# A change to a kernel

A Trainium2 kernel in raw Bass. Each change is traced through the code before it is run; then its result is given, and at the end why.

## The inputs

From the reference program:

~~~python
D_MODEL = 1024
BATCH = 1
SEQ = 128
DEPTH = 2
DEC_BATCH = 1
DEC_SEQ = 1024
PAST_LEN = 256
GRID_W = 64
D_HY = 512
HY_ORDER = 2
HY_EMB = 33
HY_FFN = 64
HY_FAST_DECAY = 0.3
HY_SLOW_DECAY = 1.5
HY_TARGET = 1e-2
AT_HEADS = 4
AT_DH = 64
AT_DV = 2 * AT_DH
D_AT = AT_HEADS * AT_DV
Q_BLOCK = 128
ROPE_BASE = 10000.0
D_PL = 512
POOL_WINDOWS = (2, 4, 8, 16)
POOL_GC = D_PL // 4
N_BRANCH = 3
NORM_EPS = 1e-6
IN_SPLITS = (3 * D_HY, D_HY, AT_HEADS * 2 * AT_DH, AT_HEADS * 2 * AT_DH, AT_HEADS * AT_DV, D_AT, D_PL, D_PL, N_BRANCH * D_MODEL)
D_IN = 3 * D_HY + D_HY + 2 * AT_HEADS * 2 * AT_DH + AT_HEADS * AT_DV + D_AT + 2 * D_PL + N_BRANCH * D_MODEL
kernel_name = "hybrid_hyena_diffattn_pool_dit_step"
F32 = jnp.float32
_drawn_inputs = setup_inputs
def setup_inputs(seed: int = 0) -> dict:
    key = jax.random.key(seed)
    ks = iter(jax.random.split(key, 40))
    def nrm(shape, s):
        return jax.random.normal(next(ks), shape, F32) * s
    D = D_MODEL
    return {
        'x_prompt': nrm((BATCH, SEQ, D), 1.0),
        'x_sample': nrm((DEC_BATCH, DEC_SEQ, D), 1.0),
        'cache_k': nrm((DEC_BATCH, DEPTH, PAST_LEN, AT_HEADS, 2, AT_DH), 1.0),
        'cache_v': nrm((DEC_BATCH, DEPTH, PAST_LEN, AT_HEADS, AT_DV), 1.0),
        'c': nrm((DEC_BATCH, D), 1.0),
        'c_ctx': nrm((D,), 1.0),
        'norm_g': 1.0 + nrm((DEPTH, D), 0.05),
        'w_ada': nrm((DEPTH, D, 3 * D), 0.5 * D ** -0.5),
        'b_ada': nrm((DEPTH, 3 * D), 0.02),
        'w_in': nrm((DEPTH, D, D_IN), D ** -0.5),
        'hy_conv_w': nrm((DEPTH, 3, 3 * D_HY), 0.5),
        'hy_conv_b': nrm((DEPTH, 3 * D_HY), 0.02),
        'hy_f_w1': nrm((DEPTH, HY_EMB, HY_FFN), HY_EMB ** -0.5),
        'hy_f_b1': nrm((DEPTH, HY_FFN), 0.1),
        'hy_f_w2': nrm((DEPTH, HY_FFN, HY_FFN), HY_FFN ** -0.5),
        'hy_f_b2': nrm((DEPTH, HY_FFN), 0.1),
        'hy_f_w3': nrm((DEPTH, HY_FFN, 2 * HY_ORDER * D_HY), HY_FFN ** -0.5),
        'hy_freq': 1.0 + nrm((DEPTH, 2, HY_FFN), 0.1),
        'hy_bias': nrm((DEPTH, HY_ORDER, D_HY), 0.5),
        'q_norm_g': 1.0 + nrm((DEPTH, AT_DH), 0.05),
        'k_norm_g': 1.0 + nrm((DEPTH, AT_DH), 0.05),
        'lam_q': nrm((DEPTH, 2, AT_DH), 0.1),
        'lam_k': nrm((DEPTH, 2, AT_DH), 0.1),
        'subln_g': 1.0 + nrm((DEPTH, AT_DV), 0.05),
        'pool_w': nrm((DEPTH, 4, POOL_GC, POOL_GC), POOL_GC ** -0.5),
        'pool_scale': 1.0 + nrm((DEPTH, D_PL), 0.1),
        'w_hy_o': nrm((DEPTH, D_HY, D), D_HY ** -0.5),
        'w_at_o': nrm((DEPTH, D_AT, D), D_AT ** -0.5),
        'w_pl_o': nrm((DEPTH, D_PL, D), D_PL ** -0.5),
        'w_out': nrm((DEPTH, D, D), D ** -0.5),
    }
def setup_inputs(seed=0):
    import zlib
    import numpy as np
    out = dict(_drawn_inputs(seed))
    spreads = {}
    factors = {'cache_k': 4.847,
     'cache_v': 4.224,
     'hy_conv_b': 31.905,
     'hy_f_w1': 9.304,
     'hy_f_b1': 24.27,
     'hy_f_w2': 9.015,
     'hy_f_b2': 23.571,
     'hy_f_w3': 10.3,
     'hy_freq': 23.27,
     'q_norm_g': 8.0,
     'lam_q': 8.0,
     'lam_k': 8.0,
     'subln_g': 8.0,
     'pool_scale': 3.858}
    for name, (base, spread) in spreads.items():
        noise = np.random.default_rng([zlib.crc32(name.encode()), seed]).standard_normal(out[name].shape)
        drawn = base * np.exp(spread * noise) if base else spread * noise
        out[name] = __import__('jax').numpy.asarray(drawn.astype(out[name].dtype))
    for name, factor in factors.items():
        out[name] = (out[name] * factor).astype(out[name].dtype)
    return out
~~~

## The kernel

This version passes the check below. Parts that the changes do not touch are left out, as marked.

~~~python
import math
from contextlib import ExitStack, contextmanager
import numpy as np
import concourse.bass as bass
from concourse import mybir
ALU = mybir.AluOpType
ACT = mybir.ActivationFunctionType
AX_X = mybir.AxisListType.X
F32 = mybir.dt.float32
F32R = mybir.dt.float32r
P = 128
D_MODEL = 1024
DEPTH = 2
TS = 1024
TP = 128
NT = TS + TP
PAST = 256
# ... lines 18 to 22 left out
DV = 128
# ... lines 24 to 31 left out
KEYS = TS + PAST
QT = TS // P
# ... lines 34 to 86 left out
def project(pe, outs, wh, wl, xh, xl, kt, ready=None, at=lambda k: k):
    for k in range(kt):
        if ready is not None:
            ready(k)
        for n, (w, x) in enumerate(((wh, xh), (wh, xl), (wl, xh))):
# ... lines 92 to 97 left out
def build(nc, A, O):
    with ExitStack() as top:
# ... lines 100 to 103 left out
        ps = top.enter_context(nc.psum_tensor("ps", [P, 8, 512], F32))
# ... lines 105 to 107 left out
        ones = keep("ones", [P, P])
# ... lines 109 to 121 left out
        with phase(nc, "start") as ph:
            s_in = ph.sem("in")
            with nc.Block() as block:
                @block.sync
                def _(sp):
                    sp.dma_start(ident[:], A["ident"]).then_inc(s_in, 16)
                    sp.dma_start(ones[:], A["ones"]).then_inc(s_in, 16)
# ... lines 129 to 132 left out
        filters(nc, A, ps, modn, cond_kept, ident, ones, sums, x_state, H_dram, Hp_dram, hinv, split)
        with nc.Fori(0, DEPTH) as l, nc.sbuf_tensor("low", [P, CT, NT], F32) as low, \
# ... lines 135 to 137 left out
            with ExitStack() as hctx:
# ... lines 139 to 145 left out
                with ExitStack() as qctx:
# ... lines 147 to 149 left out
                    with nc.sbuf_tensor("w_raw1", [P, KD, P], F32) as raw1:
                        keys_values(nc, A, O, l, ps, par, pr, modn, mod, ident, ones, sums, x_state, hh, hl, low, qraw, kraw,
                                    craw, (fraw, raw1), fwh, fwl, lam, gain, qk, vrows)
                    attention(nc, A, O, l, ps, pr, ident, ones, qk, vrows, mix, hh, hl, low, qraw, kraw, craw, fraw, fwh,
# ... lines 154 to 156 left out
            with ExitStack() as hctx:
# ... lines 158 to 164 left out
                output(nc, A, O, l, ps, mod, merged, hh, hl, wo, woh, wol, ones, sums, x_state)
# ... lines 166 to 175 left out
def filters(nc, A, ps, modn, cond_kept, ident, ones, sums, x_state, H_dram, Hp_dram, hinv, split):
    NU, NS = UNITS_F, TILES_F
# ... lines 178 to 180 left out
    with phase(nc, "fspec") as ph:
# ... lines 182 to 187 left out
        both = ph.sb("both", [P, CT, 2, NT])
# ... lines 189 to 209 left out
        S = {n: ph.sem(n) for n in names}
# ... lines 211 to 240 left out
        with nc.Block() as block:
            @block.sync
            def _(sp):
# ... lines 244 to 292 left out
                def store_spectrum(m):
# ... lines 294 to 298 left out
                    elif t % 2 == 0:
# ... lines 300 to 302 left out
                sp.dma_start(condb, A["cond"].to_broadcast([P, 2, D_MODEL])).then_inc(S["cond"], 16)
# ... lines 304 to 342 left out
                for n in range(NU):
                    if n + 1 < NU:
                        load_w3(n + 1)
                    for s in range(NS):
# ... lines 347 to 351 left out
                        elif m + 2 < NU * NS:
# ... lines 353 to 373 left out
            def _(pe):
# ... lines 375 to 449 left out
                for i in range(NT // P):
                    last = pe.matmul(ps[:, 5, i:i + 1], xs[0][:, i * P:(i + 1) * P], ones[:, 0:1], start=True, stop=True)
# ... lines 452 to 472 left out
            def _(dve):
# ... lines 474 to 511 left out
                def folds(n, ct, f):
# ... lines 513 to 516 left out
                    elif q == 0:
# ... lines 518 to 615 left out
            def _(pool):
                def both_of(n, ct):
# ... lines 618 to 629 left out
                    elif ct < 3:
                        pool.wait_ge(S["lo"], 1)
                    t = taps[:, u % 2]
                    pool.tensor_tensor(both[:, ct, 0], t[:, 0], t[:, 1], ALU.add).then_inc(S["both"], 1)
                    pool.tensor_tensor(both[:, ct, 1], t[:, 0], t[:, 1], ALU.subtract).then_inc(S["both"], 1)
# ... lines 635 to 729 left out
def keys_values(nc, A, O, l, ps, par, pr, modn, mod, ident, ones, sums, x_state, hh, hl, low, qraw, kraw, craw, raws,
                fwh, fwl, lam, gain, qk, vrows):
    TT = NT // P
    NQ = 2 * HEADS
    CACHE_T = PAST // P
    with phase(nc, "qkv") as ph:
# ... lines 736 to 741 left out
        mean = ph.sb("mean", [P, TT])
        root = ph.sb("root", [P, TT])
# ... lines 744 to 750 left out
        sq, by_cos, turned, swapped, rstd = qraw[:, 0], qraw[:, 1], kraw[:, 0], kraw[:, 1], kraw[:, 0]
        cos, sin, rot = low[:, 0], low[:, 1], low[:, 2:4]
        names = ("par", "w0", "w1", "in", "wv", "cos", "sin", "sw", "mean", "root", "spr", "rstd", "fac", "z", "hf", "nhi", "nlo",
                 "hi", "lo", "mm", "ev", "sum", "rt", "rc", "wide", "sp6", "spread", "bycos", "turn", "added", "qr", "st0", "st1",
                 "wvh", "wvl", "vmm", "vev", "vst0", "vst1", "dve", "gains", "lam", "lps", "lexp", "q")
        S = {n: ph.sem(n) for n in names}
# ... lines 757 to 767 left out
        with nc.Block() as block:
# ... lines 769 to 837 left out
            def _(pe):
                pe.wait_ge(S["root"], 1)
                for n in range(TT):
                    last = pe.matmul(ps[:, n // 3, (n % 3) * P:(n % 3 + 1) * P], root[:, n:n + 1].to_broadcast([P, P]),
# ... lines 842 to 885 left out
                def squares(t):
# ... lines 887 to 891 left out
                    for n in range(TT):
                        last = pe.matmul(ps[:, 6, 2 * n:2 * n + 2], sq[:, n * P:(n + 1) * P], pairs[:, 0:P:DH],
# ... lines 894 to 913 left out
                for t in range(2, TT):
                    for half in range(2):
                        value(t, half)
                    if t == 4:
                        pe.wait_ge(S["qr"], NQ)
                        pe.wait_ge(S["lam"], 1)
                        pe.matmul(ps[:, 7, 0:2], ones[0:DH, :], lam[0:DH, 0:2], start=True, stop=True
                                  ).then_inc(S["lps"], 1)
            @block.scalar
            def _(act):
# ... lines 924 to 936 left out
                def evict(t):
# ... lines 938 to 945 left out
                    nc.scalar.activation(three(sq), banks(b)[:, :, 0:CH], ACT.Square).then_inc(S["ev"], 1)
# ... lines 947 to 950 left out
                def widen(t):
# ... lines 952 to 954 left out
                    nc.scalar.copy(wide[:].rearrange("p (n c) -> p n c", c=DH),
                                   roots[:].unsqueeze(2).to_broadcast([P, 2 * TT, DH])).then_inc(S["wide"], 1)
# ... lines 957 to 996 left out
            def _(pool):
# ... lines 998 to 1001 left out
                pool.wait_ge(S["mean"], 1)
                pool.tensor_tensor(root[:], mean[:], power[:].to_broadcast([P, TT]), ALU.pow).then_inc(S["root"], 1)
# ... lines 1004 to 1015 left out
            def _(dve):
                chain = Chain(dve, S["dve"])
                chain(dve.memset(power[:], -0.5))
                dve.tensor_scalar(mean[:], sums[:], 1.0 / D_MODEL, EPS, ALU.mult, ALU.add).then_inc(S["mean"], 1)
# ... lines 1020 to 1026 left out
                dve.tensor_scalar(gains[:, 0:HEADS], pr("q_g").to_broadcast([P, HEADS]), DH ** -0.5, None, ALU.mult
                                  ).then_inc(S["gains"], 1)
                dve.tensor_copy(gains[:, HEADS:NQ], pr("k_g").to_broadcast([P, HEADS])).then_inc(S["gains"], 1)
# ... lines 1030 to 1078 left out
def mixers_in(nc, A, l, ps, pr, mod, modn, cond_kept, hh, hl, v, aux, fold, fraw, fwh, fwl, mix):
    with phase(nc, "mixin") as ph:
# ... lines 1081 to 1094 left out
        S = {n: ph.sem(n) for n in names}
# ... lines 1096 to 1108 left out
        with nc.Block() as block:
# ... lines 1110 to 1211 left out
            def _(act):
# ... lines 1213 to 1257 left out
                for t in range(T_END):
# ... lines 1259 to 1262 left out
                    elif t < T_Z:
# ... lines 1264 to 1352 left out
def long_conv(nc, A, l, ps, ident, v, fold, mix, H_dram, Hp_dram, hinv, tables):
    NS, NB, Q = 32, 28, FOLD // 2
    with phase(nc, "conv") as ph:
# ... lines 1356 to 1373 left out
        S = {n: ph.sem(n) for n in names}
        s_h, s_d = (S["h0"], S["h1"]), (S["d0"], S["d1"], S["d2"], S["d3"])
        KT = (0, 2, 1, 3)
# ... lines 1377 to 1391 left out
        with nc.Block() as block:
            @block.sync
            def _(sp):
                def matrix(o, s):
                    if s >= 4:
                        sp.wait_ge(S["mm"], NB * o + s - 3)
                    elif o:
# ... lines 1399 to 1442 left out
            def _(pe):
# ... lines 1444 to 1455 left out
                def forward(o, p):
                    i, base = p % 4, 16 * (p // 4)
                    for n, b in enumerate(parts(p)):
                        s = (0 if p < 4 else 12) + 2 * i + n
                        if p < 4:
# ... lines 1461 to 1464 left out
                            elif i == 1:
# ... lines 1466 to 1468 left out
                        else:
# ... lines 1470 to 1473 left out
                            elif i == 1:
# ... lines 1475 to 1483 left out
                def back(o, s, cts, first, last_one):
# ... lines 1485 to 1487 left out
                    elif s < 24:
                        slot, base = 2 * (s - 20), Y(o)
                        pe.wait_ge(S["zl"], 16 * o + 8 + 2 * (s - 20) + 1)
                    elif s < 28:
# ... lines 1492 to 1666 left out
                    multiplied(o, 6)
                    spectrum_low(o, 5)
                    multiplied(o, 7)
                    spectrum_low(o, 6)
                    spectrum_low(o, 7)
                    dve.wait_ge(S["pev"], o + 1)
                    dve.wait_ge(S["x"], 16 * o + 16)
                    for ct in range(CT):
                        dve.wait_ge(S["evS"], CT * o + ct + 1)
                        for cols, part in ((slice(0, FOLD), fold[:, 0, ct, :]),
                                           (slice(FOLD, TS), fold[:, 0, ct, ::-1]),
                                           (slice(TS, NT), xp[:, ct * P:(ct + 1) * P])):
                            dve.scalar_tensor_tensor(out=v[:, ct, cols], in0=v[:, ct, cols], scalar=bias[:, o, ct:ct + 1],
                                                     in1=part, op0=ALU.mult, op1=ALU.add).then_inc(S["vb"], 1)
                        dve.wait_ge(S["vb"], 3 * (CT * o + ct) + 3)
                        dve.tensor_tensor(v[:, ct], v[:, ct], x[:, ct], ALU.mult).then_inc(S["xv"], 1)
                    dve.wait_ge(S["xv"], CT * (o + 1))
                    dve.wait_ge(S["zl"], 16 * o + 16)
                    dve.wait_ge(S["ninv"], 1)
                    for ct in range(CT):
                        dve.wait_ge(S["T"], CT * o + ct + 1)
                        bank = ps[:, X(o) + ct, :]
                        dve.scalar_tensor_tensor(out=odd[:, ct, 0:FOLD], in0=bank, scalar=inv[:, o, 2 * ct:2 * ct + 1],
                                                 in1=x[:, ct, 0:FOLD], op0=ALU.mult, op1=ALU.mult)
                        dve.scalar_tensor_tensor(out=odd[:, ct, FOLD:TS], in0=bank[:, ::-1],
                                                 scalar=ninv[:, o, 2 * ct:2 * ct + 1], in1=x[:, ct, FOLD:TS], op0=ALU.mult,
                                                 op1=ALU.mult).then_inc(S["odd"], 1)
                        dve.wait_ge(S["odd"], CT * o + ct + 1)
                        dve.tensor_tensor(v[:, ct, 0:TS], v[:, ct, 0:TS], odd[:, ct], ALU.add).then_inc(S["yd"], 1)
                        if o == 0:
                            dve.wait_ge(S["yd"], ct + 1)
                            halves(dve, fold[:, :, ct], v[:, ct], S["fold"])
def halves(dve, dst, src, sem):
    Q = FOLD // 2
    for arr, op in enumerate((ALU.add, ALU.subtract)):
        dve.tensor_tensor(dst[:, arr, ..., 0:Q], src[..., 0:Q], src[..., TS - 1:TS - 1 - Q:-1], op).then_inc(sem, 1)
        dve.tensor_tensor(dst[:, arr, ..., Q:FOLD], src[..., FOLD - 1:Q - 1:-1], src[..., FOLD:FOLD + Q], op).then_inc(sem, 1)
def attention(nc, A, O, l, ps, pr, ident, ones, qk, vrows, mix, hh, hl, low, qraw, kraw, craw, fraw, fwh, fwl,
              lam, gain, gates, tables):
    NKEY = KEYS + TP
    CACHE_T = PAST // P
    KT, VT = KEYS // P, NKEY // P
    G = 2
    UNITS = [(u, u * P, 0, KEYS) for u in range(QT)] + [(QT, TS, KEYS, TP)]
# ... lines 1711 to 1717 stand in the diff
        kh = ph.sb("kh", [P, 2, NKEY], F32R)
        kl = ph.sb("kl", [P, 2, NKEY], F32R)
        vh = ph.sb("vh", [P, VT, P], F32R)
        vl = ph.sb("vl", [P, VT, P], F32R)
        wh = ph.sb("wh", [P, 3, KT, P], F32R)
        wl = ph.sb("wl", [P, 3, KT, P], F32R)
        fout = ph.sb("fout", [P, 2, CH])
        nmax = ph.sb("nmax", [P, 2])
        total = ph.sb("total", [P, 2, 2])
        ratio = ph.sb("ratio", [P, 2])
        zeps = ph.sb("zeps", [P, QT + 1])
        nk = ph.sb("nk", [P, P])
        mean = ph.sb("mean", [P, G])
        root = ph.sb("root", [P, G])
        power = ph.sb("power", [P, 1])
        spare = low[:].rearrange("p c n -> p (c n)")
        prob0 = spare[:, 0:2 * KEYS].rearrange("p (a n) -> p a n", a=2)
        prob1 = spare[:, 2 * KEYS:3 * KEYS]
        og, sq, y = (spare[:, 3 * KEYS + i * G * P:3 * KEYS + (i + 1) * G * P] for i in range(3))
        names = ("q", "v", "ctr", "kh", "kc", "kl", "kl1", "qh", "ql", "ql1", "cl", "vh", "vl", "nk", "nkst",
                 "s", "max", "exp", "w", "tr", "wh", "wl", "pv", "o", "sum", "mean", "rt", "bc", "y",
                 "st", "dve", "fw", "fhi", "flo", "fmm", "fev", "fst0", "fst1", "tab")
        S = {n: ph.sem(n) for n in names}
        s_fst = (S["fst0"], S["fst1"])
        fills = {u: [(a, min(4, n // P - a)) for a in range(0, n // P, 4)] for u, _, _, n in UNITS}
        F_OF, f_all = {}, 0
        for u, *_ in UNITS:
            F_OF[u] = f_all
            f_all += len(fills[u])
        NU, NPV, NX = len(UNITS), QT // G + 1, 2 * len(UNITS)
        NLOAD = 16 * (8 + 2 * CACHE_T)
        flat = ps[:].rearrange("p b n -> p (b n)")
        keys_turned = ps[:, 4, 0:2 * CACHE_T * P].rearrange("p (c n) -> p c n", c=2)
        new_turned = ps[:, 5, 0:P]
        STEP_CHUNKS = {0: (0, 1), 1: (2, 3), 2: (4, 5), 3: (6,), 4: (7, 8), 5: (9,), 6: (10, 11), 7: (12,), 8: (13, 14),
                       9: (15, 16, 17)}
        PV_OF = {2 * g + 3: g for g in range(3)}
        SUMS_OF = {2 * g + 4: g for g in range(3)}
        SPREAD_OF = {2 * g + 5: g for g in range(2)}
        def members(g):
            us = (QT,) if g == NPV - 1 else (2 * g, 2 * g + 1)
# ... lines 1759 to 1766 stand in the diff
            with eng.Fori(0, HEADS - 1) as h:
                body(h, False)
            body(HEADS - 1, True)
        with nc.Block() as block:
            @block.sync
            def _(sp):
                def load(h):
                    for t, dst in enumerate((qraw, kraw)):
                        for c in range(2):
                            for d in range(2):
                                sp.dma_start(dst[d * DH:(d + 1) * DH, c], qk[t, h][c * DH:(c + 1) * DH, :]
                                             ).then_inc(S["q"], 16)
                    hc = bass.ds(h * P, P)
                    for t in range(CACHE_T):
                        src = A["cache_k"][l, t * P:(t + 1) * P, hc].rearrange("p (c n) -> p c n", c=2)
                        for d in range(2):
                            sp.dma_start(craw[:, t, :, d], src).then_inc(S["q"], 16)
                def load_values(h):
                    hc = bass.ds(h * P, P)
                    sp.dma_start(vraw[:, 0:QT], vrows[0:QT, :, hc].rearrange("t p c -> p t c")).then_inc(S["v"], 16)
                    sp.dma_start(vraw[:, QT:KT], A["cache_v"][l, :, hc].rearrange("(t p) c -> p t c", p=P)
                                 ).then_inc(S["v"], 16)
                    sp.dma_start(vraw[:, KT], vrows[QT, :, hc]).then_inc(S["v"], 16)
                def store_gate(h, c):
                    sp.wait_ge(S["fev"], NCH * h + c + 2)
                    n = c % 3
                    sp.dma_start(gates[TILES_H * h + c // 3][:, n * CH:(n + 1) * CH], fout[:, c % 2]
                                 ).then_inc(s_fst[c % 2], 16)
                def store_y(h, g):
                    sp.wait_ge(S["y"], NPV * h + g + 2)
                    us = members(g)
                    if us == (2 * g, 2 * g + 1):
                        sp.dma_start(mix[5, h][:, us[0] * P:(us[0] + 2) * P], y).then_inc(S["st"], 32)
                    elif len(us) == 2:
                        for i, u in enumerate(us):
                            sp.dma_start(mix[5, h][:, u * P:(u + 1) * P], y[:, i * P:(i + 1) * P]).then_inc(S["st"], 16)
                    else:
                        sp.dma_start(mix[5, h][:, TS:NT], y[:, 0:P]).then_inc(S["st"], 32)
                def body(h, last):
                    sp.wait_ge(S["ql"], h + 1)
                    sp.wait_ge(S["ql1"], h + 1)
                    sp.wait_ge(S["kl"], h + 1)
                    sp.wait_ge(S["kl1"], h + 1)
                    sp.wait_ge(S["cl"], h + 1)
# ... lines 1811 to 1813 left out
                    for u in range(NU + 1):
                        cs = STEP_CHUNKS[u]
                        if 1 <= u < NU:
                            sp.dma_start(tables[N_TAB * h + u - 1], A["dft_conv"][N_TAB * h + u - 1]).then_inc(S["tab"], 16)
                        if u == NU:
                            store_y(h, 2)
                            store_gate(h, cs[0])
                            store_y(h, 3)
                            store_gate(h, cs[1])
                            store_gate(h, cs[2])
                            store_y(h, 4)
                        else:
                            for c in cs:
                                store_gate(h, c)
                            if u in SPREAD_OF:
                                store_y(h, SPREAD_OF[u])
                        if u == 2 and not last:
                            sp.wait_ge(S["vl"], h + 1)
                            load(h + 1)
                heads(sp, body)
                sp.wait_ge(S["st"], 32 * (NPV * HEADS + 1))
                sp.wait_ge(S["nkst"], 16 * (HEADS + 1))
                for b in range(2):
                    sp.wait_ge(s_fst[b], 16 * (NCH * HEADS // 2 + 1))
                sp.wait_ge(S["fw"], 16 * (N_BRANCH * KD + 2))
                sp.wait_ge(S["tab"], 16 * N_TAB * HEADS)
            @block.tensor
            def _(pe):
                def turn_keys(h):
                    pe.wait_ge(S["q"], NLOAD * h + 16)
                    for c in range(2):
                        for t in range(CACHE_T):
                            pe.transpose(keys_turned[:, c, t * P:(t + 1) * P],
                                         craw[:, t, c].rearrange("p d n -> p (d n)"), ident[:])
                    for c in range(2):
                        last = pe.transpose(new_turned[:, c * DH:(c + 1) * DH], kraw[0:DH, c, TS:NT], ident[0:DH, 0:DH])
                    last.then_inc(S["ctr"], 1)
                def gate(h, c, half):
                    q, j = NCH * h + c, c // 3
                    if half == 0:
                        if c % 3 == 0:
                            pe.wait_ge(S["flo"], TILES_H * h + j + 1)
                        pe.wait_ge(S["fev"], q + 1)
                        pe.wait_ge(S["o"], NPV * h + (c > 6) + (c > 9) + (c > 12) + 1)
                    for k in range(half * KD // 2, (half + 1) * KD // 2):
                        for n, (w, x) in enumerate(((fwh, hh), (fwh, hl), (fwl, hh))):
                            last = pe.matmul(ps[:, X_BANK, 0:CH], w[:, j % 2, k, :], x[:, k, (c % 3) * CH:(c % 3 + 1) * CH],
                                             start=(k == 0 and n == 0), stop=(k == KD - 1 and n == 2))
                    if half == 1:
                        last.then_inc(S["fmm"], 1)
                def pieces(u):
                    n = UNITS[u][3]
                    return [(at, min(512, n - at)) for at in range(0, n, 512)]
                def high_keys(h, u, c):
                    _, q0, k0, _ = UNITS[u]
                    if u == 0 and c == 0:
                        pe.wait_ge(S["ql"], h + 1)
                        pe.wait_ge(S["ql1"], h + 1)
                        pe.wait_ge(S["kl"], h + 1)
                        pe.wait_ge(S["kl1"], h + 1)
                        pe.wait_ge(S["cl"], h + 1)
                        pe.wait_ge(S["y"], NPV * h + 1)
                    elif u == 0:
                        pe.wait_ge(S["nk"], h + 1)
                    pe.wait_ge(S["exp"], NX * h + 2 * u + c + 1)
                    for at, width in pieces(u):
                        pe.matmul(flat[:, 1536 * c + at:1536 * c + at + width], qs[:, c, q0:q0 + P],
                                  kh[:, c, k0 + at:k0 + at + width], start=True, stop=False)
                def low_keys(h, *maps):
                    lists = [pieces(u) for u, _ in maps]
                    n = max(len(p) for p in lists)
                    for i in range(n):
                        for (u, c), p in zip(maps, lists):
                            k = i - (n - len(p))
                            if k < 0:
                                continue
                            (at, width), (_, q0, k0, _), rows = p[k], UNITS[u], slice(c * DH, (c + 1) * DH)
                            last = pe.matmul(flat[:, 1536 * c + at:1536 * c + at + width], qs[rows, c, q0:q0 + P],
                                             kl[rows, c, k0 + at:k0 + at + width], start=False, stop=True)
                            if k == len(p) - 1:
                                last.then_inc(S["s"], 1)
# ... lines 1895 to 1906 stand in the diff
                        last = pe.transpose(ps[:, T_BANK, q * P:(q + 1) * P],
                                            prob0[:, u % 2, (at + q) * P:(at + q + 1) * P], ident[:])
                    last.then_inc(S["tr"], 1)
                def with_v(h, g):
                    v0, kt = (KT, 1) if g == NPV - 1 else (0, KT)
                    us = members(g)
                    top = max(us)
                    pe.wait_ge(S["wl"], f_all * h + F_OF[top] + len(fills[top]) + 1)
                    if g == 0:
                        pe.wait_ge(S["vl"], h + 1)
                    if g < NPV - 2:
                        pe.wait_ge(S["fev"], NCH * h + STEP_CHUNKS[2 * g + 3][0] + 2)
                    elif g == NPV - 2:
                        pe.wait_ge(S["exp"], NX * h + NX + 2)
                    slots = slice(us[0] % 3, us[-1] % 3 + 1, us[-1] % 3 - us[0] % 3) if len(us) == 2 else None
                    for k in range(kt):
                        for m, (a, b) in enumerate(((vh, wh), (vh, wl), (vl, wh))):
                            moving = b[:, us[0] % 3, k, :] if slots is None else b[:, slots, k, :]
                            out = pv_area(g) if slots is None else pv_area(g).rearrange("p (a n) -> p a n", a=2)
                            last = pe.matmul(out, a[:, v0 + k, :], moving, start=(k == 0 and m == 0),
                                             stop=(k == kt - 1 and m == 2))
# ... lines 1928 to 1947 stand in the diff
                    turn_keys(h)
                    a, b = STEP_CHUNKS[0]
                    gate(h, a, 0)
                    gate(h, a, 1)
                    high_keys(h, 0, 0)
                    high_keys(h, 0, 1)
                    low_keys(h, (0, 0), (0, 1))
                    gate(h, b, 0)
                    gate(h, b, 1)
                    high_keys(h, 1, 0)
                    low_keys(h, (1, 0))
                    for u in range(1, NU):
                        cs = STEP_CHUNKS[u]
                        if u > 1:
                            high_keys(h, u, 1)
                        if u in SUMS_OF:
                            sums(h, SUMS_OF[u])
                        if u in SPREAD_OF:
                            spread(h, SPREAD_OF[u])
                        gate(h, cs[0], 0)
                        turn(h, u - 1, 0)
                        gate(h, cs[0], 1)
                        if u == 1:
                            high_keys(h, u, 1)
                        if u + 1 < NU:
                            high_keys(h, u + 1, 0)
                            low_keys(h, (u, 1), (u + 1, 0))
                        else:
                            low_keys(h, (u, 1))
                        turn(h, u - 1, 1)
                        if u in PV_OF:
                            with_v(h, PV_OF[u])
                            turn(h, u - 1, 2)
                        else:
                            gate(h, cs[1], 0)
                            turn(h, u - 1, 2)
                            gate(h, cs[1], 1)
                    a, b, c = STEP_CHUNKS[NU]
                    spread(h, NPV - 3)
                    with_v(h, NPV - 2)
                    gate(h, a, 0)
                    turn(h, NU - 1, 0)
                    sums(h, NPV - 2)
                    gate(h, a, 1)
                    spread(h, NPV - 2)
                    gate(h, b, 0)
                    with_v(h, NPV - 1)
                    gate(h, b, 1)
                    sums(h, NPV - 1)
                    gate(h, c, 0)
                    spread(h, NPV - 1)
                    gate(h, c, 1)
                with pe.Fori(0, HEADS) as h:
                    body(h, False)
            @block.scalar
            def _(act):
                def load_gate(t):
                    act.dma_start(fraw[:], A["w_mg"][l, t]).then_inc(S["fw"], 16)
                def gate_high(t, b):
                    act.wait_ge(S["fw"], 16 * t + 16)
                    nc.scalar.copy(fwh[:, b], fraw[:]).then_inc(S["fhi"], 1)
                def gate_out(h, c):
                    q, j = NCH * h + c, c // 3
                    act.wait_ge(S["fmm"], q + 1)
                    act.wait_ge(s_fst[c % 2], 16 * (NCH // 2 * h + c // 2) + 16)
                    nc.scalar.activation(fout[:, c % 2], ps[:, X_BANK, 0:CH], ACT.Tanh, scale=0.5).then_inc(S["fev"], 1)
                    t = TILES_H * h + j
# ... lines 2015 to 2019 left out
                def split_keys(h):
                    act.wait_ge(S["q"], NLOAD * h + 16)
                    act.wait_ge(S["s"], NX * h + 1)
                    nc.scalar.copy(kh[:, :, 0:TS], kraw[:, :, 0:TS]).then_inc(S["kh"], 1)
                    nc.scalar.copy(kh[:, :, KEYS:NKEY], kraw[:, :, TS:NT]).then_inc(S["kh"], 1)
                    act.wait_ge(S["ctr"], h + 1)
                    nc.scalar.copy(kh[:, :, TS:KEYS], keys_turned).then_inc(S["kc"], 1)
                    act.wait_ge(S["nkst"], 16 * h + 16)
                    nc.scalar.copy(nk[:], new_turned).then_inc(S["nk"], 1)
                def softmax(h, u, c):
                    n = UNITS[u][3]
                    act.wait_ge(S["max"], NX * h + 2 * u + c + 1)
# ... lines 2032 to 2034 left out
                    nc.scalar.activation(dst[:, 0:n], flat[:, 1536 * c:1536 * c + n], ACT.Exp,
                                         bias=nmax[:, c:c + 1], accum_out=total[:, u % 2, c:c + 1]
                                         ).then_inc(S["exp"], 1)
                def high(h, u, f):
                    act.wait_ge(S["tr"], f_all * h + F_OF[u] + f + 1)
                    at, cnt = fills[u][f]
                    if f == 0:
                        act.wait_ge(S["pv"], NPV * h + (0 if u < 3 else (u - 3) // 2 + 1) + 1)
                    nc.scalar.copy(weights(wh, u, at, cnt),
                                   ps[:, T_BANK, 0:cnt * P].rearrange("p (k c) -> p k c", c=P)
                                   ).then_inc(S["wh"], 1)
                def take(h, g):
                    act.wait_ge(S["pv"], NPV * h + g + 2)
                    act.wait_ge(S["y"], NPV * h + g + 1)
                    width = len(members(g)) * P
                    nc.scalar.copy(og[:, 0:width], pv_area(g))
                    nc.scalar.activation(sq[:, 0:width], pv_area(g), ACT.Square).then_inc(S["o"], 1)
                def body(h, last):
# ... lines 2053 to 2061 left out
                    for u in range(1, NU):
                        cs = STEP_CHUNKS[u]
                        high(h, u - 1, 0)
                        gate_out(h, cs[0])
# ... lines 2066 to 2070 left out
                        if u not in PV_OF:
                            gate_out(h, cs[1])
# ... lines 2073 to 2075 left out
                    take(h, NPV - 2)
                    high(h, NU - 1, 0)
                    gate_out(h, a)
                    take(h, NPV - 1)
                    gate_out(h, b)
                    gate_out(h, c)
                act.sem_inc(S["exp"], 2)
# ... lines 2083 to 2089 left out
            def _(pool):
# ... lines 2091 to 2097 left out
                def inverse_root(h, g):
                    pool.wait_ge(S["mean"], NPV * h + g + 1)
                    if g:
                        pool.wait_ge(S["bc"], NPV * h + g)
                    n = len(members(g))
                    pool.tensor_tensor(root[:, 0:n], mean[:, 0:n], power[:].to_broadcast([P, n]),
                                       ALU.pow).then_inc(S["rt"], 1)
                def body(h, last):
                    rest_of_keys(h)
                    for u in range(NU + 1):
# ... lines 2108 to 2116 left out
                        if u in SUMS_OF:
                            inverse_root(h, SUMS_OF[u])
# ... lines 2119 to 2123 left out
            def _(dve):
                chain = Chain(dve, S["dve"])
                dve.sem_inc(S["wl"], 1)
# ... lines 2127 to 2132 left out
                for b in range(2):
                    dve.sem_inc(s_fst[b], 16)
                chain(dve.memset(power[:], -0.5))
                def split(h):
                    dve.wait_ge(S["q"], NLOAD * h + 16)
                    dve.wait_ge(S["s"], NX * h + 1)
                    dve.tensor_copy(qs[:], qraw[:]).then_inc(S["qh"], 1)
                    dve.wait_ge(S["qh"], h + 1)
                    dve.tensor_tensor(qs[DH:P, 0], qraw[DH:P, 0], qs[DH:P, 0].bitcast(F32), ALU.subtract
                                      ).then_inc(S["ql"], 1)
                    dve.wait_ge(S["kh"], 2 * h + 2)
                    dve.tensor_tensor(kl[:, :, KEYS:NKEY], kraw[:, :, TS:NT], kh[:, :, KEYS:NKEY].bitcast(F32),
                                      ALU.subtract).then_inc(S["kl"], 1)
                    dve.wait_ge(S["kc"], h + 1)
                    dve.tensor_tensor(kl[:, :, TS:KEYS], keys_turned, kh[:, :, TS:KEYS].bitcast(F32),
                                      ALU.subtract).then_inc(S["cl"], 1)
                    dve.tensor_tensor(qs[0:DH, 1], qraw[0:DH, 1], qs[0:DH, 1].bitcast(F32), ALU.subtract
                                      ).then_inc(S["ql1"], 1)
                def paired(u, c):
                    return 1 if (u, c) == (0, 0) or (c == 1 and 0 < u < NU - 1) else 0
                def maximum(h, u, c):
                    dve.wait_ge(S["s"], NX * h + 2 * u + c + 2 + paired(u, c))
                    n = UNITS[u][3]
                    dve.tensor_reduce(nmax[:, c:c + 1], flat[:, 1536 * c:1536 * c + n], AX_X, ALU.max,
                                      negate=True).then_inc(S["max"], 1)
                def combine(h, u):
                    dve.wait_ge(S["exp"], NX * h + 2 * u + 4)
                    z0, z1, to = total[:, u % 2, 0:1], total[:, u % 2, 1:2], ratio[:, u % 2:u % 2 + 1]
                    at = 2 * (u // G) + members(u // G).index(u)
                    chain.mark(dve.scalar_tensor_tensor(out=zeps[:, at:at + 1], in0=z0, scalar=EPS, in1=z0, op0=ALU.mult,
                                                        op1=ALU.mult))
                    chain(dve.reciprocal(to, z1))
                    chain(dve.scalar_tensor_tensor(out=to, in0=to, scalar=lam[:, 3:4], in1=z0, op0=ALU.mult,
                                                   op1=ALU.mult))
                    n = UNITS[u][3]
                    dve.scalar_tensor_tensor(out=prob0[:, u % 2, 0:n], in0=prob1[:, 0:n], scalar=to,
                                             in1=prob0[:, u % 2, 0:n], op0=ALU.mult, op1=ALU.add).then_inc(S["w"], 1)
                def low(h, u, f):
                    dve.wait_ge(S["wh"], f_all * h + F_OF[u] + f + 1)
                    at, cnt = fills[u][f]
                    dve.tensor_tensor(weights(wl, u, at, cnt),
                                      ps[:, T_BANK, 0:cnt * P].rearrange("p (k c) -> p k c", c=P),
                                      weights(wh, u, at, cnt).bitcast(F32), ALU.subtract
                                      ).then_inc(S["wl"], 1)
# ... lines 2177 to 2183 stand in the diff
                    dve.wait_ge(S["bc"], NPV * h + g + 1)
# ... lines 2185 to 2191 stand in the diff
                    maximum(h, 0, 1)
                    combine(h, 0)
                    maximum(h, 1, 0)
                    for u in range(1, NU):
                        if u in SUMS_OF:
                            means(h, SUMS_OF[u])
                        if u in SPREAD_OF:
                            scale(h, SPREAD_OF[u])
                        low(h, u - 1, 0)
                        maximum(h, u, 1)
                        low(h, u - 1, 1)
                        if u + 1 < NU:
                            maximum(h, u + 1, 0)
                        combine(h, u)
                        low(h, u - 1, 2)
                    scale(h, NPV - 3)
                    low(h, NU - 1, 0)
                    means(h, NPV - 2)
                    scale(h, NPV - 2)
                    means(h, NPV - 1)
                    scale(h, NPV - 1)
                with dve.Fori(0, HEADS) as h:
                    with chain.loop(h, HEADS, per=3 * NU):
                        body(h)
def branches_out(nc, A, l, ps, v, hh, hl, mix, merged, wo, woh, wol, gates):
    NP = N_BRANCH * KD
    with phase(nc, "branch") as ph:
        raw = ph.sb("raw", [P, 2, CT, P])
        wh = ph.sb("wh", [P, 2, CT, P], F32R)
        wl = ph.sb("wl", [P, 2, CT, P], F32R)
        yin = ph.sb("yin", [P, 2, NT])
        gate = ph.sb("gate", [P, 2, NT])
        names = ("w0", "w1", "hi", "lo", "z", "y0", "y1", "yh", "yl", "g0", "g1", "p", "t", "wo", "woh", "wol", "mh", "ml")
        S = {n: ph.sem(n) for n in names}
        s_w, s_y, s_g = (S["w0"], S["w1"]), (S["y0"], S["y1"]), (S["g0"], S["g1"])
        def banks(b):
            return ps[:, 3 * b:3 * b + 3, :]
        def three(ap):
            return ap.rearrange("p (c n) -> p c n", c=3)
        def block_of(q):
            return CT * ((q // CT) % 2) + q % CT
        def y_of(q):
            return v[:, q] if q < CT else yin[:, q % 2]
        with nc.Block() as block:
            @block.sync
            def _(sp):
# ... lines 2238 to 2241 left out
                def load_gate(i):
                    if 2 <= i < KD + 2:
                        sp.wait_ge(S["p"], i - 1)
                    elif i >= 2:
                        sp.wait_ge(S["t"], i - 1 - KD)
                    sp.dma_start(gate[:, i % 2], gates[i]).then_inc(s_g[i % 2], 16)
# ... lines 2248 to 2269 left out
            def _(pe):
                def product(i, ks):
# ... lines 2272 to 2276 left out
                    for k in ks:
# ... lines 2278 to 2280 left out
                        for n, (w, x) in enumerate(((wh, hh), (wh, hl), (wl, hh))):
# ... lines 2282 to 2328 left out
            def _(pool):
                for i in range(NP):
                    pool.wait_ge(S["hi"], i + 1)
                    pool.tensor_tensor(wl[:, i % 2], raw[:, i % 2], wh[:, i % 2].bitcast(F32), ALU.subtract
# ... lines 2333 to 2337 left out
            def _(dve):
# ... lines 2339 to 2344 left out
                for i in range(NP):
# ... lines 2346 to 2348 left out
                    dst = merged[:, m] if i < KD else gate[:, b]
                    ins = dve.scalar_tensor_tensor(out=three(dst), in0=three(gate[:, b]), scalar=1.0,
                                                   in1=banks(b)[:, :, 0:CH], op0=ALU.add, op1=ALU.mult)
                    ins.then_inc(S["p"], 1)
                    if i >= KD:
                        dve.wait_ge(S["p"], i + 1)
                        dve.tensor_tensor(merged[:, m], merged[:, m], gate[:, b], ALU.add).then_inc(S["t"], 1)
# ... lines 2356 to 2363 left out
def output(nc, A, O, l, ps, mod, merged, mh, ml, raw, wh, wl, ones, sums, x_state):
    TT = NT // P
    with phase(nc, "out") as ph:
        x = ph.sb("x", [P, 2, NT])
        sq = ph.sb("sq", [P, 2, NT])
        acc = ph.sb("acc", [P, NT])
        gcol = ph.sb("gcol", [P, KD, 2])
        names = ("w0", "w1", "x0", "x1", "st0", "st1", "mh", "ml", "hi", "lo", "mm", "gc", "xo", "sq", "acc", "ssm")
        S = {n: ph.sem(n) for n in names}
# ... lines 2373 to 2375 left out
        def squared(m):
            return acc[:] if m == 0 else sq[:, m % 2]
        with nc.Block() as block:
            @block.sync
            def _(sp):
                def load(m):
                    b = m % 2
                    if m >= 2:
# ... lines 2384 to 2387 left out
                        sp.wait_ge(S["sq"], m - 1)
# ... lines 2389 to 2402 left out
            def _(act):
# ... lines 2404 to 2408 left out
                def square(m):
# ... lines 2410 to 2412 left out
                    nc.scalar.activation(squared(m), x[:, m % 2], ACT.Square).then_inc(S["sq"], 1)
# ... lines 2414 to 2420 left out
            def _(pool):
                def low(m):
                    b = m % 2
                    pool.wait_ge(S["hi"], m - 1)
                    pool.tensor_tensor(wl[:, b], raw[:, b], wh[:, b].bitcast(F32), ALU.subtract).then_inc(S["lo"], 1)
                for m in range(KD):
                    if m + 2 < KD:
                        low(m + 2)
                    if 1 <= m < KD - 1:
                        pool.wait_ge(S["sq"], m + 1)
# ... lines 2431 to 2434 left out
            def _(pe):
                def product(m):
# ... lines 2437 to 2441 left out
                    project(pe, chunks(ps[:, 3 * b:3 * b + 3, :]), wh[:, b], wl[:, b], mh, ml, KD, ready, place
# ... lines 2443 to 2446 left out
                for n in range(TT):
                    pe.matmul(ps[:, 6, n:n + 1], acc[:, n * P:(n + 1) * P], ones[:, 0:1], start=True, stop=True)
                pe.wait_ge(S["sq"], KD)
                for n in range(TT):
                    last = pe.matmul(ps[:, 6, TT + n:TT + n + 1], squared(KD - 1)[:, n * P:(n + 1) * P], ones[:, 0:1],
# ... lines 2452 to 2501 left out
def constants():
    n = np.arange(FOLD)
    C = {"ident": np.eye(P), "ones": np.ones((P, P)), "sgn": ((-1.0) ** np.arange(P))[None]}
    taps, forward, inverse = [], {}, {}
    for e in range(2):
        tiles = {}
        for kind in "cs":
# ... lines 2509 to 2525 left out
    C["dft_conv"] = _split(np.concatenate([pair(1, "sc"), inverse[1, "s"], pair(0, "cs"), inverse[0, "c"],
# ... lines 2527 to 2539 left out
    for length in (TS, TP):
# ... lines 2541 to 2545 left out
        decays.append(np.exp(-(pos * decay_rate).astype(np.float64)).T)
# ... lines 2547 to 2553 left out
    C["rope_cos"] = np.concatenate([np.cos(ang), np.ones((P, TP))], axis=1)
    C["rope_sin"] = np.concatenate([np.sin(ang) * np.where(np.arange(P) % 2, 1.0, -1.0)[:, None], np.zeros((P, TP))], axis=1)
    C["pairs"] = np.kron(np.eye(2), np.ones((DH, DH)))
# ... lines 2557 to 2568 left out
def lay_out(I):
# ... lines 2570 to 2609 left out
    lam_init = np.array([0.8 - 0.6 * math.exp(-0.3 * n) for n in range(DEPTH)])
# ... lines 2611 to 2614 left out
def kernel(**inputs):
# ... lines 2616 to 2625 left out
    return (y[TS:][None], y[:TS][None], r["out_new_k"].reshape(1, DEPTH, TP, HEADS, 2, DH),
            r["out_new_v"].reshape(1, DEPTH, TP, HEADS, DV))
~~~

## The check

Each version is built for the chip and then run in the instruction-level simulator with its race detector on. The run must end, and the outputs must be finite and agree with the reference within bounds. A version can fail by a data race, a semaphore race, a deadlock, NaN or inf, wrong values, a read of memory that it has not written, or a refusal by the build. The simulator fills memory that was never written with NaN and refuses most reads of bytes that still belong to an earlier tile.

## Change 1, to the kernel above

~~~diff
--- before.py
+++ after.py
@@ -1711,7 +1711,8 @@
     TILES_H = N_BRANCH * KD // HEADS
     NCH = 3 * TILES_H
     N_TAB = 32 // HEADS
-    T_BANK, X_BANK, TAIL_BANK = 6, 7, 2
+    T_BANK, X_BANK, TAIL_BANK, SPREAD_BANK = 6, 7, 2, 5
+    FREE = KEYS - 2 * 512
     with phase(nc, "attn") as ph:
         vraw = kraw[:].rearrange("p c n -> p (c n)")[:, 0:VT * P].rearrange("p (t n) -> p t n", n=P)
         qs = ph.sb("qs", [P, 2, NT], F32R)
@@ -1759,8 +1760,10 @@
             return tuple(sorted(us, key=lambda u: u % 3))
         def pv_area(g):
             return ps[:, {NPV - 2: 0, NPV - 1: 1}.get(g, X_BANK), 0:len(members(g)) * P]
-        def norm_area(g, width):
-            return ps[:, T_BANK if g < NPV - 2 else TAIL_BANK, 0:width]
+        def sum_area(g, width):
+            return ps[:, TAIL_BANK, FREE:FREE + width] if g < NPV - 2 else ps[:, TAIL_BANK, 0:width]
+        def spread_area(g, width):
+            return ps[:, SPREAD_BANK, FREE:FREE + width] if g < NPV - 2 else ps[:, TAIL_BANK, 0:width]
         def weights(dst, u, at, cnt):
             return dst[:, u % 3, at:at + cnt, :]
         def heads(eng, body):
@@ -1895,12 +1898,6 @@
                 def turn(h, u, f):
                     if f == 0:
                         pe.wait_ge(S["w"], NU * h + u + 1)
-                        if u + 1 in SUMS_OF:
-                            pe.wait_ge(S["mean"], NPV * h + SUMS_OF[u + 1] + 1)
-                        elif u + 1 in SPREAD_OF:
-                            pe.wait_ge(S["y"], NPV * h + SPREAD_OF[u + 1] + 2)
-                        elif u + 1 == NU:
-                            pe.wait_ge(S["y"], NPV * h + 4)
                     at, cnt = fills[u][f]
                     pe.wait_ge(S["wl"], f_all * h + F_OF[u] + f + 1)
                     for q in range(cnt):
@@ -1928,20 +1925,14 @@
                     last.then_inc(S["pv"], 1)
                 def sums(h, g):
                     pe.wait_ge(S["o"], NPV * h + g + 2)
-                    if g < NPV - 2:
-                        u = 2 * g + 3
-                        pe.wait_ge(S["wl"], f_all * h + F_OF[u] + 1)
                     for j in range(len(members(g))):
-                        last = pe.matmul(norm_area(g, G)[:, j:j + 1], sq[:, j * P:(j + 1) * P], ones[:, 0:1], start=True,
+                        last = pe.matmul(sum_area(g, G)[:, j:j + 1], sq[:, j * P:(j + 1) * P], ones[:, 0:1], start=True,
                                          stop=True)
                     last.then_inc(S["sum"], 1)
                 def spread(h, g):
                     pe.wait_ge(S["rt"], NPV * h + g + 1)
-                    if g < NPV - 2:
-                        u = 2 * g + 4
-                        pe.wait_ge(S["wl"], f_all * h + F_OF[u] + 1)
                     for j in range(len(members(g))):
-                        last = pe.matmul(norm_area(g, G * P)[:, j * P:(j + 1) * P], root[:, j:j + 1].to_broadcast([P, P]),
+                        last = pe.matmul(spread_area(g, G * P)[:, j * P:(j + 1) * P], root[:, j:j + 1].to_broadcast([P, P]),
                                          ident[:], start=True, stop=True)
                     last.then_inc(S["bc"], 1)
                 def body(h, last):
@@ -2177,7 +2168,7 @@
                 def means(h, g):
                     dve.wait_ge(S["sum"], NPV * h + g + 1)
                     n = len(members(g))
-                    dve.scalar_tensor_tensor(out=mean[:, 0:n], in0=norm_area(g, n), scalar=1.0 / DV,
+                    dve.scalar_tensor_tensor(out=mean[:, 0:n], in0=sum_area(g, n), scalar=1.0 / DV,
                                              in1=zeps[:, G * g:G * g + n], op0=ALU.mult, op1=ALU.add
                                              ).then_inc(S["mean"], 1)
                 def scale(h, g):
@@ -2185,7 +2176,7 @@
                     dve.wait_ge(S["st"], 32 * (NPV * h + g + 1))
                     width = len(members(g)) * P
                     dve.scalar_tensor_tensor(out=y[:, 0:width], in0=og[:, 0:width], scalar=gain[:],
-                                             in1=norm_area(g, width), op0=ALU.mult, op1=ALU.mult).then_inc(S["y"], 1)
+                                             in1=spread_area(g, width), op0=ALU.mult, op1=ALU.mult).then_inc(S["y"], 1)
                 def body(h):
                     split(h)
                     maximum(h, 0, 0)
~~~

### Trace

1. Hunks, in order.
 - Constants: adds `SPREAD_BANK = 5` and `FREE = KEYS - 2 * 512` = 1280 − 1024 = 256.
 - `norm_area` splits in two. For g < 3 (NPV = 5), `sum_area` is bank 2 from column 256 and `spread_area` is bank 5 from column 256. For g = 3, 4 both stay in bank 2 from column 0.
 - `turn`: drops waits on S["mean"] and S["y"].
 - `sums`, `spread`: drop waits on S["wl"]; the matmul outputs move.
 - `means`, `scale`: the DVE inputs move to the new areas.

2. Shapes and columns. Scores of map c lie at `flat[:, 1536 * c + at ...]`. For u = 0..7, `pieces(u)` gives (0,512), (512,512), (1024,256). Map 0 fills banks 0, 1 and bank 2 columns 0–255. Map 1 fills banks 3, 4 and bank 5 columns 0–255. `sum_area(g, 2)` is bank 2 columns 256–257; `spread_area(g, 256)` is bank 5 columns 256–511. Byte ranges are disjoint from the scores and end inside the bank. Each DVE instruction still takes a single PSUM tensor, so operands are legal.

3. Names. `sum_area` is written by `sums` and read by `means` after S["sum"]. `spread_area` is written by `spread` and read by `scale` after S["bc"]. Both pairs use the same g on both sides, so no unwritten byte is read. No `norm_area` use remains in the printed hunks.

4. Removed waits in `turn` and `sums`/`spread`. They kept transposes in bank 6 from overwriting sums or spreads not yet read, and the reverse. For g < 3 nothing of this kind is in bank 6 any more, so that reuse is gone. For `u + 1 == NU`, `turn(h, NU - 1 ...)` is not involved: it is `turn(7)` inside u = 8, whose S["y"] wait is not needed for bank 6. The rest of `turn` still waits on S["w"] and S["wl"], which protects its own transposes.

5. Bank 2, `sums` at u = 4, g = 0. Does an accumulation group stand open there? In iteration 3 the PE issues `high_keys(h, 4, 0)` and then `low_keys(h, (3, 1), (4, 0))`, so the map 0 group of u = 4 closes with `stop=True` before iteration 4. Iteration 4 begins with `high_keys(h, 4, 1)` (banks 3–5), then `sums`. The next map 0 group, `high_keys(h, 5, 0)`, comes later and starts afresh. The same holds at u = 6; at u = 8 the scores use only 128 columns of bank 0. No partial sum is hurt in bank 2.

6. Bank 5, `spread` at u = 5, g = 0 (`SPREAD_OF` = {5: 0, 7: 1}). PE order in iteration 5: `high_keys(h, 5, 1)`, `spread(h, 0)`, a gate half, `turn(h, 4, 0)`, a gate half, `high_keys(h, 6, 0)`, `low_keys(h, (5, 1), (6, 0))`. The first call writes bank 5 columns 0–255 with `start=True, stop=False`. The group is then open across `spread`.

7. What does `spread` do to it? Its two matmuls have `start=True, stop=True`, to columns 256–383 and 384–511 of bank 5 on all 128 partitions. The Trainium skill's PSUM page states that a first matmul clears the written bits of the whole 2 KiB bank over the quadrants written, not only of its own columns, and that data stays. So bits of columns 0–255 become clear, and `spread` sets only those of 256–511.

8. Then `low_keys` runs its third piece for (5, 1): `flat[:, 2560:2816]`, bank 5 columns 0–255, with `start=False`. Bits being clear, it overwrites. The high product is lost and only `qs[rows, 1] · kl[rows, 1]` remains, which is the small correction term. Does anything close this, such as a reopened group? No line between the two rewrites columns 0–255. MATMULs go in program order, so this happens on every schedule, in each head, at u = 5 and again at u = 7.

9. Size of the error. Keys 1024–1279 are the cached keys, drawn with factor 4.847, and the query gain with factor 8. `split` forms `kl` as `keys_turned` minus `kh`, a rounding residue, so those scores of map 1 collapse to near zero. `maximum` and `softmax` for (5, 1) and (7, 1) take them as true scores, and `combine` scales that map by lambda. Thus 256 of 1024 sample rows are wrong in every head, yet finite, since max subtraction still bounds the exponentials.

10. Does the third spread, `spread(h, NPV - 3)` after the loop, do likewise? `high_keys(h, 8, 1)` has one 128-wide piece in bank 3, already closed by `low_keys(h, (8, 1))`. It harms nothing.

11. Bank conflicts between engines. `means(h, 0)` reads bank 2 while `high_keys(h, 5, 0)` may write it; that call waits on S["exp"] for (4, 0), which does not follow `means`. Likewise `scale(h, 0)` reads bank 5 while `low_keys(h, (5, 1) ...)` may write it, the S["y"] wait having been removed. Columns differ, but the skill gives the collision per bank and quadrant. Many gate matmuls stand between, so an actual overlap in time needs a late DVE. Whether `sums` can meet the exponential of (4, 0) in bank 2 rests on ACT lines left out.

12. Weighing. The cleared bits in bank 5 are certain on every schedule and on a chip give finite wrong scores. The bank conflicts of step 11 are unordered accesses, possible rather than certain to overlap, and come second. No wait lacks its increment, so a hang is not expected. The forecast is wrong values, with a data race as the next likely report.

Verdict before the run: it gives wrong values (chance of passing: 6 in 100).

### Result

The version failed with a data race.

~~~text
PsumBankConflict: PSUM bank conflict (core 0): PE WRITE(ps) and the earlier DVE READ(ps) both use PSUM bank 2, partitions 0-31, and nothing orders them: the earlier instruction is DVE instruction #551 and engine PE is only synchronized with DVE instructions through #550.
Prior Instruction I-7723 : DVE TensorReduce wait:S[attn_s]>=R[DVE_tmp_7714] out=[dt.float32@attn_nmax_set:[[2, 128], [1, 1]]] in=[dt.float32@ps_set:[[4096, 128], [1, 1280]]] op=AluOpType.max axis=AxisListType.X negate=True  update:S[attn_max]++1
Current Instruction I-6418 :  PE Matmult wait:S[attn_o]>=R[PE_tmp_6415] out=[dt.float32@ps_set+1280:[[4096, 128], [1, 1]]] in=[dt.float32@ones_set:[[128, 128], [1, 1]], dt.float32@low_set+4096:[[4608, 128], [1, 128]]] start_tensor_calc=True stop_tensor_calc=True tile_size=(128, 128) tile_position=(0, 0) 
~~~

## Trying a fix

The PE write at `ps_set+1280` is bank 2, column 256: the first matmul of `sums` for g < 3. DVE instruction #551 is the 1280-column `maximum` of a map 0, which also reads bank 2. At u = 4, `maximum(h, 4, 0)` follows `low(h, 2, 1)`, while PE has waited only for that `low`, through `turn(h, 2, 2)`. The new `sum_area` put `sums` in this bank. A repair can place it after the scores' exponential and before the next scores, with `means` finished between: just before `high_keys(h, u + 1, 0)`, whose S["exp"] count is known to be reachable there. Bank 5 has the same slip, plus step 8's cleared bits, so `spread` belongs between the exponential of (u - 1, 1) and `high_keys(h, u, 1)`, with S["y"] waited for.

~~~diff
--- before.py
+++ after.py
@@ -1950,10 +1950,10 @@
                     for u in range(1, NU):
                         cs = STEP_CHUNKS[u]
+                        if u in SPREAD_OF:
+                            pe.wait_ge(S["exp"], NX * h + 2 * u + 2)
+                            spread(h, SPREAD_OF[u])
+                            pe.wait_ge(S["y"], NPV * h + SPREAD_OF[u] + 2)
                         if u > 1:
                             high_keys(h, u, 1)
-                        if u in SUMS_OF:
-                            sums(h, SUMS_OF[u])
-                        if u in SPREAD_OF:
-                            spread(h, SPREAD_OF[u])
                         gate(h, cs[0], 0)
                         turn(h, u - 1, 0)
@@ -1961,4 +1961,10 @@
                         if u == 1:
                             high_keys(h, u, 1)
+                        if u in SUMS_OF:
+                            if u + 1 < NU:
+                                pe.wait_ge(S["exp"], NX * h + 2 * u + 3)
+                            sums(h, SUMS_OF[u])
+                            if u + 1 < NU:
+                                pe.wait_ge(S["mean"], NPV * h + SUMS_OF[u] + 1)
                         if u + 1 < NU:
                             high_keys(h, u + 1, 0)
~~~

Each borrowed bank is now used only between the last read of one score map and the first write of the next, and no group is open in it. The exponential waits also cover the maxima, since `softmax` waits for S["max"]. The last `spread` of bank 5 is ordered before the next head's `turn_keys` through `means` and S["rt"]. The main risk is a deadlock, if a left-out ACT or Pool line needs `inverse_root` before `gate_out(h, cs[0])` can finish; that looks unlikely. Chance of passing: 85 in 100.

The patched version passed the check.

The run confirms that the new order satisfies the race detector and ends without the feared deadlock; nothing was run on a chip. The patch cures the fault: the conflicting accesses are now ordered by waits. The borrowed columns stay, but the next scores' matmuls can no longer overlap `means` or `scale`. The move of `spread` was never run alone, so its hunk is not proven separately. Bank 5 did not have quite the same slip: in change 1 `spread` already followed `high_keys(h, u, 1)`, whose S["exp"] wait put it after the readers of map 1 of u - 1. On the printed lines, what lacked an order there was the read by `scale` against the score writes of `low_keys(h, (u, 1), ...)`, and the new S["y"] wait supplies it.

## Why change 1 failed

The Trainium skill's PSUM page gives the deciding rule: two engines must be ordered per bank and quadrant, even at disjoint columns. Before the change these sums lay in bank 6, apart from the scores, and the S["wl"] wait in `sums` ordered them after that bank's reader. A chip would be exposed too: the skill says a colliding reader mostly gets wrong data. Whether the two overlap in time is not run.

The trace in hindsight. Step 5 is true in what it states but stopped short. It asked of bank 2 only "Does an accumulation group stand open there?" and closed with "No partial sum is hurt in bank 2", without asking whether the finished scores still had a reader.

Step 11 stated the bank rule, yet tested later score writes against `means` and `scale`, not the `sums` write against `maximum`. It noted that the exponential of (4, 0) rests on unseen ACT lines, since S["o"] comes from `take`, but did not ask the same of the maximum on the DVE. Step 12 ranked the conflicts as needing overlap; the message objects to missing order, and `sums` in iteration 4 precedes `spread` in iteration 5.

Step 4 misplaced `u + 1 == NU`: with NU = 9 it is `turn(h, NU - 1, 0)` after the loop. That is harmless, since its spread left bank 6.

The cleared bits of steps 6–9 follow from the skill, but no run showed them, as the race came first. The patched version lacks that fault: in iterations 5 and 7 it issues `spread` before `high_keys(h, u, 1)`, when the map 1 group of u - 1 is already closed.

To carry over. When a result is moved into spare columns of a PSUM bank that holds other data, list the accesses of the other engines to the same bank and quadrants. For the new write, compute which wait value proves each earlier one done; for the new read, find the wait that holds back the next access of that bank by another engine, reads included. Then check open accumulation groups in the same bank.
